# A change to a kernel

A Trainium2 kernel in raw Bass. Each change is traced through the code before it is run; then its result is given, and at the end why.

## The inputs

From the reference program:

~~~python
D_MODEL = 1024
BATCH = 1
SEQ = 256
DEPTH = 2
MEM_LEN = 256
EPS = 1e-6
N_A = DEPTH // 2
N_B = DEPTH - N_A
SSM_EXPAND = 2
D_INNER = SSM_EXPAND * D_MODEL
SSM_HEADDIM = 64
SSM_HEADS = D_INNER // SSM_HEADDIM
SSM_GROUPS = 4
SSM_HPG = SSM_HEADS // SSM_GROUPS
D_STATE = 128
D_CONV = 4
SSD_CHUNK = 256
CONV_DIM = D_INNER + 2 * SSM_GROUPS * D_STATE
IN_PROJ_DIM = D_INNER + CONV_DIM + SSM_HEADS
ATT_HEADS = 16
ATT_HEADDIM = D_MODEL // ATT_HEADS
MOBA_BLOCK = 256
MOBA_TOPK = 3
Q_CHUNK = 64
REL_BUCKETS = 32
REL_MAX_DIST = 128
MEM_HEADS = 4
MEM_HEADDIM = D_MODEL // MEM_HEADS
D_FF = -(-8 * D_MODEL // (3 * 256)) * 256
SEQ_ALIGN = 256
kernel_name = 'yoco_ssd_moba_hybrid'
_drawn_inputs = setup_inputs
def setup_inputs(seed: int = 0) -> dict:
    key = jax.random.key(seed)
    ks = jax.random.split(key, 32)
    f32 = jnp.float32
    D = D_MODEL
    def nrm(k, shape, fan_in):
        return jax.random.normal(k, shape, f32) * (fan_in ** -0.5)
    def gain(k, shape):
        return 1.0 + 0.05 * jax.random.normal(k, shape, f32)
    dt0 = jnp.exp(jax.random.uniform(ks[7], (N_A, SSM_HEADS), f32)
                  * (math.log(0.1) - math.log(0.001)) + math.log(0.001))
    dt0 = jnp.maximum(dt0, 1e-4)
    return {
        'x': jax.random.normal(ks[0], (BATCH, SEQ, D), f32),
        'mem': jax.random.normal(ks[1], (BATCH, MEM_LEN, D), f32),
        'mix_pre_g': gain(ks[2], (DEPTH, D)),
        'mix_post_g': gain(ks[3], (DEPTH, D)),
        'ssm_w_in': nrm(ks[4], (N_A, D, IN_PROJ_DIM), D),
        'ssm_conv_w': nrm(ks[5], (N_A, D_CONV, CONV_DIM), D_CONV),
        'ssm_conv_b': 0.01 * jax.random.normal(ks[6], (N_A, CONV_DIM), f32),
        'ssm_dt_bias': dt0 + jnp.log(-jnp.expm1(-dt0)),
        'ssm_a_log': jnp.log(jax.random.uniform(ks[8], (N_A, SSM_HEADS), f32, 1.0, 16.0)),
        'ssm_d': gain(ks[9], (N_A, SSM_HEADS)),
        'ssm_norm_g': gain(ks[10], (N_A, D_INNER)),
        'ssm_w_out': nrm(ks[11], (N_A, D_INNER, D), D_INNER),
        'kv_norm_g': gain(ks[12], (D,)),
        'w_kv': nrm(ks[13], (D, 2 * D), D),
        'moba_w_q': nrm(ks[14], (N_B, D, D), D),
        'moba_w_o': nrm(ks[15], (N_B, D, D), D),
        'rel_bias': 0.5 * jax.random.normal(ks[16], (REL_BUCKETS, ATT_HEADS), f32),
        'mem_norm_g': gain(ks[17], (D,)),
        'mem_pre_g': gain(ks[18], (DEPTH, D)),
        'mem_post_g': gain(ks[19], (DEPTH, D)),
        'mem_w_q': nrm(ks[20], (DEPTH, D, D), D),
        'mem_w_kv': nrm(ks[21], (DEPTH, D, 2 * D), D),
        'mem_w_o': nrm(ks[22], (DEPTH, D, D), D),
        'ffn_pre_g': gain(ks[23], (DEPTH, D)),
        'ffn_post_g': gain(ks[24], (DEPTH, D)),
        'ffn_w_gu': nrm(ks[25], (DEPTH, D, 2 * D_FF), D),
        'ffn_w_down': nrm(ks[26], (DEPTH, D_FF, D), D_FF),
    }
def setup_inputs(seed=0):
    import zlib
    import numpy as np
    out = dict(_drawn_inputs(seed))
    spreads = {}
    factors = {'ssm_conv_b': 4.614}
    for name, (base, spread) in spreads.items():
        noise = np.random.default_rng([zlib.crc32(name.encode()), seed]).standard_normal(out[name].shape)
        drawn = base * np.exp(spread * noise) if base else spread * noise
        out[name] = jnp.asarray(drawn.astype(out[name].dtype))
    for name, factor in factors.items():
        out[name] = (out[name] * factor).astype(out[name].dtype)
    return out
~~~

## The kernel

This version passes the check below. Parts that the changes do not touch are left out, as marked.

~~~python
import math
from contextlib import ExitStack
import concourse.bass as bass
from concourse import mybir
F32, F32R, BF16 = mybir.dt.float32, mybir.dt.float32r, mybir.dt.bfloat16
ALU = mybir.AluOpType
ACT = mybir.ActivationFunctionType
AX = mybir.AxisListType
P = 128
D = 1024
S = 256
ST = S // P
KD = D // P
EPS = 1e-6
DI = 2 * D
SSM_HEADS, SSM_GROUPS, NSTATE, HD = 32, 4, 128, 64
XT = DI // P
CONV = DI + 2 * SSM_GROUPS * NSTATE
CT = CONV // P
GT = XT // SSM_GROUPS
TAPS = 4
DFF = 2816
FT = DFF // P
AH = 16
MH = 4
BUCKETS, MAX_DIST = 32, 128
SLOTS = 4
UNIT = 2048
TC = UNIT // KD
MR = UNIT // D
NEG = -1e30
G_ROW, D_ROW = 32, 64
CAUS = P + S
C_ID, C_TRI, C_CAUS, C_HOT, C_END = 0, P, P + S, 2 * P + S, 2 * P + 2 * S
MOBA_UNITS = [(name, i) for i in range(D // TC) for name in ("mk", "mv")]
KIND = {"xbc": "T", "z": "T", "w_out": "M", "k0": "T", "v0": "V", "q0": "T", "wo0": "M", "gu0": "T", "down0": "M",
        "mq": "T", "mk": "T", "mv": "V", "mo": "M", "k1": "T", "v1": "V", "q1": "T", "wo1": "M", "gu1": "T", "down1": "M"}
PIECES = [
    ("xbc", 0, CONV // TC), ("z", 0, DI // TC), ("k0", 0, D // TC), ("v0", 0, 2), ("w_out", 0, XT // MR), ("v0", 2, 2),
    ("q0", 0, D // TC), ("wo0", 0, KD // MR), ("k1", 0, 2), ("gu0", 0, 2 * DFF // TC), ("down0", 0, FT // MR), ("k1", 2, 2),
    ("mq", 0, D // TC), ("v1", 0, 1), *[(name, i, 1) for name, i in MOBA_UNITS], ("v1", 1, 1), ("mo", 0, KD // MR), ("v1", 2, 2),
    ("q1", 0, D // TC), ("wo1", 0, KD // MR), ("gu1", 0, 2 * DFF // TC), ("down1", 0, FT // MR),
]
HEAD = 4
LAG = 2
WARM = [4, 2, 2]
BLAG = 1
CB_STEP = 2
SSD_FILLS = {0: ("k0", 0, 0), 2: ("k0", 0, 1), 3: ("k0", 1, 0), 5: ("k0", 1, 1), 6: ("k0", 2, 0), 8: ("k0", 2, 1),
             9: ("k0", 3, 0), 11: ("k0", 3, 1), 12: ("v0", 0, 0), 14: ("v0", 0, 1), 16: ("v0", 1, 0), 17: ("v0", 1, 1)}
U = {}
NAME_OF = []
for _name, _first, _count in PIECES:
    for _i in range(_first, _first + _count):
        U[(_name, _i)] = len(NAME_OF)
        NAME_OF.append((_name, _i))
NUNITS = len(NAME_OF)
SSD_SPLITS = {}
for _step, (_name, _i, _half) in SSD_FILLS.items():
    if _half == 0:
        SSD_SPLITS[_step], SSD_SPLITS[_step + 1] = (U[(_name, _i)] + 2, 0), (U[(_name, _i)] + 2, 1)
def freed_by(name, i):
    if name == "params" or name == "xbc":
        return "dve"
    if name in ("gu0", "gu1"):
        return "dve"
    return "act"
BANKED = [("params", 0)] + [n for n in NAME_OF if KIND[n[0]] != "M" and not (n[0] == "gu1" and n[1] < HEAD)]
V_OF = {n: v for v, n in enumerate(BANKED)}
FREED = []
_n = {"act": 0, "dve": 0}
for _name, _i in BANKED:
    _e = freed_by(_name, _i)
    _n[_e] += 1
    FREED.append((_e, _n[_e]))
def reversed_last(ap):
    dims = [list(d) for d in ap.ap]
    step, n = dims[-1]
    dims[-1] = [-step, n]
    return bass.AP(ap.tensor, ap.offset + step * (n - 1), dims)
def program(nc, A, out):
    bias_rows = nc.dram_tensor("bias_rows", [AH, 3 * P], F32).ap()
    def row_tiles(w, k0, k, c0, c):
        return w[k0 * P:(k0 + k) * P, c0:c0 + c].rearrange("(k p) n -> p k n", p=P)
    w_in = A["ssm_w_in"][0]
# ... lines 86 to 107 left out
    with ExitStack() as ctx:
        at = [16512]
        def place(name, shape, dtype, offset=None):
            size = math.prod(shape[1:]) * (2 if dtype == BF16 else 4)
            where = at[0] if offset is None else offset
            if offset is None:
                at[0] += -(-size // 32) * 32
            return nc.alloc_sbuf_tensor_at(name, shape, dtype, offset=where)
        def sem(name):
            return ctx.enter_context(nc.semaphore(name))
        hi = place("w_hi", [P, SLOTS, UNIT], F32R)
        raw_at = at[0]
        raw = place("w_raw", [P, SLOTS, UNIT], F32)
        lo = place("w_lo", [P, SLOTS, UNIT], F32R, raw_at)
# ... lines 122 to 124 left out
        memT_hi = place("memT_hi", [P, KD, S], F32R)
        memT_lo = place("memT_lo", [P, KD, S], F32R)
# ... lines 127 to 135 left out
        stats = place("stats", [P, 6, 32], F32)
        gT = place("gT", [P, XT], F32)
        dT = place("dT", [P, XT], F32)
        small = place("small", [P, 8], F32)
        eps_col, one_col = small[:, 0:1], small[:, 1:2]
        phase = -(-at[0] // 128) * 128
        PHASE = 49152
# ... lines 143 to 169 left out
        def shared(name, shape, dtype, offset):
            t = place(name, shape, dtype, scratch + offset)
            return t, offset + math.prod(shape[1:]) * (2 if dtype == BF16 else 4)
# ... lines 173 to 198 left out
        bank = ctx.enter_context(nc.psum_tensor("bank", [P, 8, 512], F32))
        msum = [bank[:, 4 + 2 * t:6 + 2 * t, :].rearrange("p b n -> p (b n)") for t in range(ST)]
        w_loaded = [sem(f"w_loaded{s}") for s in range(SLOTS)]
        w_hi_done = sem("w_hi_done")
        w_lo_done = sem("w_lo_done")
        head_half = sem("head_half")
        w_used = sem("w_used")
        m_quarter = sem("m_quarter")
        t_out = {"act": sem("t_out_act"), "dve": sem("t_out_dve")}
# ... lines 208 to 217 left out
        sum_ready = sem("sum_ready")
        stat_ready = sem("stat_ready")
# ... lines 220 to 230 left out
        brow_mm, brow_ready, brow_stored = sem("brow_mm"), sem("brow_ready"), sem("brow_stored")
# ... lines 232 to 249 left out
            def __init__(self, eng, s):
                self.eng, self.sem, self.n = eng, s, 0
            def mark(self, ins):
                ins.then_inc(self.sem, 1)
                self.n += 1
            def wait(self, i=0, per=0):
                self.eng.wait_ge(self.sem, self.n + i * per if per else self.n)
        TURN_GAIN = [A["mix_pre_g"][0], A["mem_norm_g"], A["mem_pre_g"][0], A["ffn_pre_g"][0],
                     A["mix_pre_g"][1], A["kv_norm_g"], A["mem_pre_g"][1], A["ffn_pre_g"][1]]
        POST_GAIN = [A["mix_post_g"][0], A["mem_post_g"][0], A["ffn_post_g"][0],
                     A["mix_post_g"][1], A["mem_post_g"][1], A["ffn_post_g"][1]]
        POST_TURN = [2, 3, 4, 6, 7, None]
        M_OF_POST = ["w_out", "wo0", "down0", "mo", "wo1", "down1"]
        def stat_col(n, t, after):
            return 4 + 4 * n + (2 * t + after if POST_TURN[n] is not None else t)
        def sums_in(c, half):
            return c + 1 if c < 4 else 2 * (c - 4) + 5 + half
        def last_unit(name):
            return max(u for (n, _), u in U.items() if n == name)
        def units_ahead(n):
            last = last_unit(M_OF_POST[n])
            return last + (2 if last + 1 < NUNITS and NAME_OF[last + 1][0] == "gu1" else 3)
        def added(k):
            return (GT - 1) * (k // GT) + k % GT
        def every_row(row):
            return bass.AP(row.tensor, row.offset, [[0, P]] + [list(d) for d in row.ap])
# ... lines 276 to 278 left out
            def load(u):
                name, i = NAME_OF[u]
                if u >= SLOTS:
                    sp.wait_ge(w_used, u - SLOTS + 1)
                src = unit_source(name, i)
                dst = raw[:, u % SLOTS, :].rearrange("p (k n) -> p k n", n=src.shape[-1])
                sp.dma_start(dst, src).then_inc(w_loaded[u % SLOTS], 16)
# ... lines 286 to 358 left out
        def _(pe):
            ident = const[:, C_ID:C_ID + P]
            tri_ones = const[:, C_TRI:C_TRI + S]
            def product(dst, passes, first, last):
                for n, (a, b) in enumerate(passes):
                    ins = pe.matmul(dst, a, b, start=first and n == 0, stop=last and n == len(passes) - 1,
                                    skip_group_check=True)
                return ins
# ... lines 367 to 386 left out
            def first_unit():
# ... lines 388 to 409 left out
                for k in range(KD):
                    for c in range(2):
                        if c == 0 and k == 0:
                            pe.wait_ge(first_lo, 1)
                        if c == 0 and k == KD // 2:
                            pe.wait_ge(w_lo_done, 1)
                        cols = slice(k * TC + c * P, k * TC + (c + 1) * P)
                        ins = pe.matmul(bank[:, 0, c * S:(c + 1) * S], lo[:, 0, cols], actT_hi[:, k, :],
                                        start=False, stop=k == KD - 1, skip_group_check=True)
                return ins
            def pair_unit(u, b, i=0, per=0):
                slot = u % SLOTS
                pe.wait_ge(w_hi_done, i * per + (u + 1) if per else u + 1)
                for c in range(2):
                    for k in range(KD):
                        cols = slice(k * TC + c * P, k * TC + (c + 1) * P)
                        pe.matmul(bank[:, b + c, :], hi[:, slot, cols], actT[:, k].rearrange("p e n -> p (e n)"), start=k == 0, stop=False,
                                  skip_group_check=True)
                pe.wait_ge(w_lo_done, i * per + (u + 1) if per else u + 1)
                for c in range(2):
                    for k in range(KD):
# ... lines 431 to 433 left out
                return ins
            def v_products(slot, b, act, w, halves, first=False, last=False, rows=range(KD)):
                for t in halves:
                    for k in rows:
                        cols = slice(k * TC, (k + 1) * TC)
                        ins = pe.matmul(bank[:, b, t * TC:(t + 1) * TC], act[:, k, t * P:(t + 1) * P], w[:, slot, cols],
                                        start=first and t == halves[0] and k == 0, stop=last and k == KD - 1, skip_group_check=True)
                return ins
            def v_unit(u, b, act_hi, act_lo, halves=range(2)):
                pe.wait_ge(w_hi_done, u + 1)
                v_products(u % SLOTS, b, act_hi, hi, halves, first=True)
                v_products(u % SLOTS, b, act_lo, hi, halves)
                pe.wait_ge(w_lo_done, u + 1)
                return v_products(u % SLOTS, b, act_hi, lo, halves, last=True)
            def banked(name, i, act_hi, act_lo, free=None):
                u, v = U[(name, i)], V_OF[(name, i)]
                e, n = free or FREED[v - 2]
                pe.wait_ge(t_out[e], n)
                if name in ("gu0", "gu1"):
                    pair_unit(u, 2 - i % 2 * 2).then_inc(w_used, 1)
                    return
                f = t_unit if KIND[name] == "T" else v_unit
                f(u, v % 2, act_hi, act_lo).then_inc(w_used, 1)
            def fill(name, *units):
                for i in units:
                    banked(name, i, memT_hi, memT_lo)
            def fill_half(name, i, half):
                u, v = U[(name, i)], V_OF[(name, i)]
                if half == 0:
                    e, n = FREED[v - 2]
                    pe.wait_ge(t_out[e], n)
                f = t_unit if KIND[name] == "T" else v_unit
                ins = f(u, v % 2, memT_hi, memT_lo, [half])
                if half:
                    ins.then_inc(w_used, 1)
            def loop_t(name, first, iters):
                u0, v0 = U[(name, first)], V_OF[(name, first)]
                d0 = FREED[v0][1] - 1
                with pe.Fori(0, iters) as i:
                    for j in range(5):
                        if j == 1:
                            e, n = FREED[v0 - 1]
                            pe.wait_ge(t_out[e], n)
                        if j:
                            pe.wait_ge(t_out["dve"], i * 4 + (d0 + j - 1))
                        if j < 4:
                            pair_unit(u0 + j, 2 - j % 2 * 2, i, 4).then_inc(w_used, 1)
            def m_part(name, act_hi, act_lo, ready, last_y=None):
                n = last_unit(name) - U[(name, 0)] + 1
                def part(i, t, half, r):
                    u, k = U[(name, i)], i * MR + r
                    ah, al = act_hi[:, k, t * P:(t + 1) * P], act_lo[:, k, t * P:(t + 1) * P]
                    cols = slice(r * D + half * 512, r * D + half * 512 + 512)
                    wh, wl = hi[:, u % SLOTS, cols], lo[:, u % SLOTS, cols]
                    return product(bank[:, 4 + 2 * t + half, :], [(ah, wh), (ah, wl), (al, wh)], k == 0, k == n * MR - 1)
                for i in range(n - 2):
                    ready(i)
                    pe.wait_ge(w_lo_done, U[(name, i)] + 1)
                    for t in range(ST):
                        if t and i == 0 and last_y:
                            last_y()
                        for r in range(MR):
                            for half in range(2):
                                ins = part(i, t, half, r)
                    ins.then_inc(w_used, 1)
                for t in range(ST):
                    for half in range(2):
                        for i in (n - 2, n - 1):
                            if t == 0 and half == 0:
                                ready(i)
                                pe.wait_ge(w_lo_done, U[(name, i)] + 1)
                            for r in range(MR):
                                ins = part(i, t, half, r)
                            if t and half:
                                ins.then_inc(w_used, 1)
                        if not (t and half):
                            ins.then_inc(m_quarter, 1)
            def turn(k, name=None, i=0, tokens=range(ST)):
                for t in tokens:
                    if name:
# ... lines 514 to 524 left out
            def wo1_products(i, tokens, halves, rows=range(MR)):
                u = U[("wo1", i)]
                for t in tokens:
                    for r in rows:
                        k = i * MR + r
                        ah, al = actT_hi[:, k, t * P:(t + 1) * P], actT_lo[:, k, t * P:(t + 1) * P]
                        for half in halves:
                            cols = slice(r * D + half * 512, r * D + half * 512 + 512)
                            wh, wl = hi[:, u % SLOTS, cols], lo[:, u % SLOTS, cols]
                            ins = product(bank[:, 4 + 2 * t + half, :], [(ah, wh), (ah, wl), (al, wh)], k == 0, k == KD - 1)
                return ins
# ... lines 536 to 548 left out
            def turn_done(k):
                pe.wait_ge(turn_lo, 4 * k + 4)
            def warm(n):
                with pe.Fori(0, n):
                    for _ in range(4):
                        pe.matmul(bank[:, 2, 0:S], cum3[:, 0:P], cum3[:, 0:S], start=True, stop=True, skip_group_check=True)
# ... lines 555 to 564 left out
            def steps():
                pe.wait_ge(dtw_lo_done, 1)
                for k in range(KD):
                    ins = product(bank[0:SSM_HEADS, 6, 0:S],
                                  [(dtw_hi[:, k, :], actT_hi[:, k, :]), (dtw_hi[:, k, :], actT_lo[:, k, :]), (dtw_lo[:, k, :], actT_hi[:, k, :])],
                                  k == 0, k == KD - 1)
                ins.then_inc(dt_mm, 1)
            def steps_turned():
                pe.wait_ge(dt_copied, 1)
                for t in range(ST):
                    ins = pe.transpose(bank[:, 7, t * SSM_HEADS:(t + 1) * SSM_HEADS], dt_heads[0:SSM_HEADS, t * P:(t + 1) * P],
                                       ident[0:SSM_HEADS, 0:SSM_HEADS])
                ins.then_inc(dt_turned, 1)
# ... lines 578 to 583 left out
            with pe.Fori(0, 2) as i:
                for j in range(4):
                    if j == 2:
                        pe.wait_ge(t_out["dve"], i * 4 + 5)
                    t_unit(4 + j, j, actT_hi, actT_lo, i=i, per=4).then_inc(w_used, 1)
                pe.wait_ge(t_out["dve"], i * 4 + 7)
            def cumulate():
                pe.wait_ge(const_loaded, 16)
                pe.wait_ge(dt_ready, 1)
                e, n = FREED[V_OF[("xbc", CONV // TC - 1)]]
                pe.wait_ge(t_out[e], n)
                adt = adt3[:, :, 0, :]
                product(bank[:, 2, 0:32], [(tri_ones[:, 0:P], adt[:, 0, :])], True, True)
                product(bank[:, 2, 32:64], [(tri_ones[:, P:S], adt[:, 0, :]), (tri_ones[:, 0:P], adt[:, 1, :])], True, True)
                three = [adt3[:, t].rearrange("p n h -> p (n h)") for t in range(ST)]
                product(bank[0:3 * SSM_HEADS, 3, 0:S], [(three[0], tri_ones)], True, False)
                product(bank[0:3 * SSM_HEADS, 3, P:S], [(three[1], tri_ones[:, 0:P])], False, True).then_inc(cum_mm, 1)
            for i in range(DI // TC):
                banked("z", i, actT_hi, actT_lo, FREED[V_OF[("xbc", 9)]] if i < 2 else None)
# ... lines 603 to 617 left out
            def ssd_y(j):
                g = j // GT
                pe.wait_ge(mt_ready, j + 1)
                if j >= 2:
                    pe.wait_ge(y_ready, j - 1)
                for e in range(2):
                    rows = slice(e * HD, (e + 1) * HD)
                    pe.matmul(bank[rows, 3 + j % 2 * 3, 0:S], xtok[:, j % 3, 0, rows], mt[:, j % 3, e, 0:S],
                              start=True, stop=False, skip_group_check=True)
                    ins = pe.matmul(bank[rows, 3 + j % 2 * 3, P:S], xtok[:, j % 3, 1, rows], mt[:, j % 3, e, S:CAUS],
                                    start=False, stop=True, skip_group_check=True)
                ins.then_inc(y_mm, 1)
            def ssd_ssq(g):
                pe.wait_ge(cb_ready, min(g + 3, SSM_GROUPS))
                if g:
                    pe.wait_ge(rs_ready, g)
                pe.wait_ge(ysum_added, (GT - 1) * (g + 1))
                product(bank[:, 2, 0:S], [(tri_ones[:, P:S], ysum[:, g % 2, :])], True, True).then_inc(ssq_mm, 1)
            def ssd_cb(g):
                Bt, Ct = xbc[:, XT + g, :], xbc[:, XT + SSM_GROUPS + g, :]
                product(bank[:, 2, 0:S], [(Bt[:, 0:P], Ct)], True, True)
                product(bank[:, 2, S:CAUS], [(Bt[:, P:S], Ct[:, P:S])], True, True).then_inc(cb_mm, 1)
            pe.wait_ge(brow_ready, 1)
            ssd_cb(0)
            for j in range(XT + LAG):
                if j < XT:
                    g = j // GT
                    if j:
                        pe.wait_ge(xtok_ready, j)
                    for t in range(ST):
                        ins = pe.transpose(bank[:, 7, t * P:(t + 1) * P], xbc[:, j, t * P:(t + 1) * P], ident)
                    ins.then_inc(xtok_mm, 1)
                    for e in range(2):
                        h = 2 * j + e
                        if h >= 2:
                            pe.wait_ge(decay_ready, h - 1)
                        one = sel_bf[:, h:h + 1].broadcast_to([P, P])
                        row = bank[:, 4 + h % 2, 0:CAUS]
                        pe.matmul(row, one, cum3[:], start=True, stop=False, skip_group_check=True)
                        diagonal = row.rearrange("p (b n) -> p b n", n=P)[:, 0:3:2, :]
                        pe.matmul(diagonal, id_bf[:], mask_bf[:], start=False, stop=True, skip_group_check=True).then_inc(row_mm, 1)
                    if j % GT == CB_STEP and g + 1 < SSM_GROUPS:
                        pe.wait_ge(cb_ready, g + 1)
                        if g > 1:
                            pe.wait_ge(rs_ready, g - 1)
                        ssd_cb(g + 1)
                if j < XT:
                    if j in SSD_FILLS:
                        fill_half(*SSD_FILLS[j])
                if LAG <= j < XT + LAG:
                    ssd_y(j - LAG)
                if j >= XT and j in SSD_FILLS:
                    fill_half(*SSD_FILLS[j])
                if j > LAG + 1 and (j - LAG - 2) % GT == GT - 1:
                    ssd_ssq((j - LAG - 2) // GT)
            def w_out_ready(i):
                if i == 0:
                    pe.wait_ge(xtok_ready, XT)
                if i == 2:
                    ssd_ssq(SSM_GROUPS - 1)
                pe.wait_ge(y_lo_done, i * MR // GT + 1)
            m_part("w_out", y_hi, y_lo, w_out_ready, last_y=lambda: pe.wait_ge(y_ready, XT))
            turn(2, "v0", 2)
            def memory_attention(layer):
                h0 = layer * MH
                query = f"q{layer}"
                def scores(h):
                    for name, i in ((f"k{layer}", 3), (f"v{layer}", 3), (query, h))[0 if h == 0 else 2:]:
                        e, n = FREED[V_OF[(name, i)]]
                        pe.wait_ge(t_out[e], n)
                    b = 4 + h % 2
                    if h >= 2:
                        pe.wait_ge(a_exp, h0 + h - 1)
                    for t in range(ST):
                        for kk in range(2):
                            ins = pe.matmul(bank[:, b, t * S:(t + 1) * S], qT[:, 2 * h + kk, t * P:(t + 1) * P],
                                            memK[:, 2 * h + kk, :], start=kk == 0, stop=kk == 1, skip_group_check=True)
                    ins.then_inc(a_mm, 1)
# ... lines 696 to 723 left out
            def qkv(name):
                for i in range(4):
                    banked(name, i, actT_hi, actT_lo)
            def feed_forward():
                loop_t("gu0", 0, 5)
                for i in (20, 21):
                    banked("gu0", i, actT_hi, actT_lo)
                m_part("down0", hT_hi, hT_lo, lambda i: pe.wait_ge(h_lo, i + 1))
            def head_turn(t):
                pe.wait_ge(head_up, 2 * t + 2)
                for c in range(HEAD):
                    ins = pe.transpose(bank[:, 4 + t, c * P:(c + 1) * P], hval[:, c // 2, t, c % 2 * P:(c % 2 + 1) * P], ident)
                ins.then_inc(head_turned, 1)
# ... lines 737 to 755 left out
                def first_tokens_low(i):
                    pe.wait_ge(w_lo_done, u0 + i + 1)
                    return v_products((u0 + i) % SLOTS, (2, 3, 0, 1)[i], actT_hi, lo, [0], last=i > 0)
# ... lines 759 to 796 left out
                def ready(i):
                    if i < HEAD // 2:
                        pe.wait_ge(head_lo, ST)
                    else:
                        pe.wait_ge(h_lo, FT // 2 + i - HEAD // 2 + 1)
# ... lines 802 to 816 left out
            for s in range(pairs + BLAG + 1):
# ... lines 818 to 821 left out
                if s < pairs:
                    for name in ("mq", "mk"):
                        e, n = FREED[V_OF[(name, s // 2)]]
                        pe.wait_ge(t_out[e], n)
                    if s:
                        pe.wait_ge(b_read, s)
# ... lines 828 to 843 left out
                if s > BLAG:
                    p = s - BLAG - 1
                    pe.wait_ge(b_probT, p + 1)
                    e, n = FREED[V_OF[("mv", p // 2)]]
                    pe.wait_ge(t_out[e], n)
                    if p >= 2:
                        pe.wait_ge(b_lo, p - 1)
# ... lines 851 to 863 left out
        def _(act):
            own = Own(act, act_step)
            done = [0]
            def hi_unit(u, i=0, per=0):
                count = 16 * (u // SLOTS + 1)
                act.wait_ge(w_loaded[u % SLOTS], i * 16 + count if per else count)
                act.activation(hi[:, u % SLOTS, :], raw[:, u % SLOTS, :], ACT.Copy).then_inc(w_hi_done, 1)
            def hi_part(u, part):
                assert u == done[0]
                cols = slice(part * UNIT // 2, (part + 1) * UNIT // 2)
                if part == 0 or u == 0:
                    act.wait_ge(w_loaded[u % SLOTS], 16 * (u // SLOTS + 1))
                ins = act.activation(hi[:, u % SLOTS, cols], raw[:, u % SLOTS, cols], ACT.Copy)
                if part:
                    ins.then_inc(w_hi_done, 1)
                    done[0] += 1
            def hi_upto(u):
                while done[0] <= min(u, NUNITS - 1):
                    hi_unit(done[0])
                    done[0] += 1
            def statistic_halves(c, t, src, *ready):
                first, first_mean = small[:, 2 + t:3 + t], small[:, 4 + t:5 + t]
                for half, (s, count) in enumerate(ready):
                    cols = slice(half * 512, half * 512 + 512)
                    act.wait_ge(s, count)
                    act.activation(ntmp[:, t, cols], src[:, cols], ACT.Square,
                                   accum_out=stats[:, 0, c:c + 1] if half else first).then_inc(sum_ready, 1)
                    act.wait_ge(sum_ready, sums_in(c, half))
                    if half == 0:
                        own.mark(act.activation(first_mean, first, ACT.Identity, bias=eps_col, scale=1.0 / D))
                own.wait()
                own.mark(act.activation(stats[:, 1, c:c + 1], stats[:, 0, c:c + 1], ACT.Ln, bias=first_mean, scale=1.0 / D))
                own.wait()
                act.activation(stats[:, 2, c:c + 1], stats[:, 1, c:c + 1], ACT.Exp, scale=-0.5).then_inc(stat_ready, 1)
            def statistic(c, t, src):
                act.activation(ntmp[:, t, :], src, ACT.Square, accum_out=stats[:, 0, c:c + 1]).then_inc(sum_ready, 1)
                act.wait_ge(sum_ready, c + 1)
                own.mark(act.activation(stats[:, 1, c:c + 1], stats[:, 0, c:c + 1], ACT.Ln, bias=eps_col, scale=1.0 / D))
                own.wait()
                act.activation(stats[:, 2, c:c + 1], stats[:, 1, c:c + 1], ACT.Exp, scale=-0.5).then_inc(stat_ready, 1)
            def turn(k, dst, tokens=range(ST)):
                for t in tokens:
                    for half in range(2):
                        act.wait_ge(turned, 4 * k + 2 * t + half + 1)
                        act.activation(dst[:, half * 4:half * 4 + 4, t * P:(t + 1) * P],
                                       bank[:, 4 + 2 * t + half, :].rearrange("p (q n) -> p q n", n=P),
                                       ACT.Copy).then_inc(turn_hi, 1)
            def tiles(b):
                return bank[:, b, :].rearrange("p (c n) -> p c n", n=S)
            def copy_out(name, i):
                u, v = U[(name, i)], V_OF[(name, i)]
                act.wait_ge(w_used, u + 1)
                src = tiles(v % 2)
                dst = {"mq": mqT, "mk": mkT, "mv": mV, "k0": memK, "k1": memK, "v0": memV, "v1": memV, "q0": qT, "q1": qT}[name]
                if name == "mq":
                    src = bank[:, v % 2, :].rearrange("p (c n) -> p c n", n=P)
                    dst = reversed_last(mqT[:].rearrange("p k (t n) -> p (k t) n", n=P)[:, 4 * i:4 * i + 4, :])
                elif KIND[name] == "V":
                    dst = dst[:, :, i * TC:(i + 1) * TC]
                else:
                    dst = dst[:, 2 * i:2 * i + 2, :]
                act.activation(dst, src, ACT.Copy).then_inc(t_out["act"], 1)
            def copies(name, *units):
                for i in units:
                    hi_upto(U[(name, i)] + 2)
                    copy_out(name, i)
            def m_part(name):
                hi_upto(last_unit(name) + (name != "wo1"))
            def head_cast(u):
                assert u == done[0]
                act.wait_ge(w_loaded[u % SLOTS], 16 * (u // SLOTS + 1))
                act.activation(hi[:, u % SLOTS, 0:UNIT // 2], raw[:, u % SLOTS, 0:UNIT // 2], ACT.Copy).then_inc(head_half, 1)
                done[0] += 1
            def norms_ahead():
                act.preload_act_table_set("natural_log_exp_and_others")
                last = last_unit("wo1")
                statistic_halves(stat_col(4, 0, 0), 0, msum[0], (m_quarter, 13), (m_quarter, 14))
                statistic_halves(stat_col(4, 0, 1), 0, x[:, 0, :], (x_ready, 17), (x_ready, 18))
                hi_upto(last + 1)
                turn(7, actT_hi, [0])
                hi_upto(last + 2)
                statistic_halves(stat_col(4, 1, 0), 1, msum[1], (m_quarter, 15), (w_used, last + 1))
                hi_upto(last + 3)
                head_cast(last + 4)
                statistic_halves(stat_col(4, 1, 1), 1, x[:, 1, :], (x_ready, 19), (x_ready, 20))
            def norms(n):
                act.preload_act_table_set("natural_log_exp_and_others")
                last = last_unit(M_OF_POST[n])
                statistic_halves(stat_col(n, 0, 0), 0, msum[0], (m_quarter, 3 * n + 1), (m_quarter, 3 * n + 2))
                hi_upto(last + 2)
                if POST_TURN[n] is not None:
                    statistic_halves(stat_col(n, 0, 1), 0, x[:, 0, :], (x_ready, 4 * n + 1), (x_ready, 4 * n + 2))
                statistic_halves(stat_col(n, 1, 0), 1, msum[1], (m_quarter, 3 * n + 3), (w_used, last + 1))
                if POST_TURN[n] is not None:
                    turn(POST_TURN[n], actT_hi, [0])
                    statistic_halves(stat_col(n, 1, 1), 1, x[:, 1, :], (x_ready, 4 * n + 3), (x_ready, 4 * n + 4))
                if units_ahead(n) > last + 2:
                    hi_upto(units_ahead(n))
# ... lines 962 to 973 left out
            def silu_conv(i, j):
                act.wait_ge(t_out["dve"], i * 4 + (j + 2))
                act.activation(xbc[:, bass.ds(i * 8 + 2 * j, 2), :], conv_acc[:, j % 2], ACT.Silu).then_inc(conv_silu, 1)
# ... lines 977 to 991 left out
            for i in range(DI // TC):
                hi_upto(U[("z", i)] + 2)
                if i == 1:
                    act.wait_ge(dt_mm, 1)
                    act.activation(dt_heads[0:SSM_HEADS, :], bank[0:SSM_HEADS, 6, 0:S], ACT.Copy).then_inc(dt_copied, 1)
                act.wait_ge(w_used, U[("z", i)] + 1)
                act.activation(z[:, 2 * i:2 * i + 2, :], tiles(V_OF[("z", i)] % 2), ACT.Silu).then_inc(t_out["act"], 1)
                if i == 2:
                    act.preload_act_table_set("natural_log_exp_and_others")
# ... lines 1001 to 1004 left out
                    own.mark(act.activation(dtc[:, 2], dtc[:, 1], ACT.Abs))
                    own.wait()
                    own.mark(act.activation(dtc[:, 3], dtc[:, 2], ACT.Exp, scale=-1.0))
                    own.wait()
                    act.activation(dtc[:, 4], dtc[:, 3], ACT.Ln, bias=one_col)
                    act.activation(dt_row[:, 1, :], dt_row[:, 1, :], ACT.Exp).then_inc(dt_logged, 1)
                    act.wait_ge(dt_ready, 1)
                    act.activation(dtc[:, 3], dtc[:, 4], ACT.Ln).then_inc(dt_ln, 1)
                    act.preload_act_table_set("silu_and_others")
                if i == 4:
# ... lines 1015 to 1018 left out
            def copy_cb(g):
                act.wait_ge(cb_mm, g + 1)
                act.activation(cbT[:, g % 2, :], bank[:, 2, 0:CAUS], ACT.Copy).then_inc(cb_ready, 1)
            act.preload_act_table_set("natural_log_exp_and_others")
            copy_cb(0)
            for j in range(XT + LAG + 3):
                c = j - LAG
                if j < XT:
# ... lines 1027 to 1031 left out
                    for h in (2 * j, 2 * j + 1):
                        act.wait_ge(row_mm, h + 1)
                        row, decay = bank[:, 4 + h % 2, :], mt[:, j % 3, h % 2, :]
                        act.activation(decay[:, 0:S], row[:, 0:S], ACT.Exp, bias=dtc[:, 7, 0, h:h + 1])
                        act.activation(decay[:, S:CAUS], row[:, S:CAUS], ACT.Exp, bias=dtc[:, 7, 1, h:h + 1]).then_inc(decay_ready, 1)
                    if j % GT == CB_STEP and g + 1 < SSM_GROUPS:
                        copy_cb(g + 1)
                if c == XT + 1:
                    hi_upto(U[("w_out", 3)])
                if c > 1 and c % GT == 1:
                    act.wait_ge(ssq_mm, c // GT)
                    own.mark(act.activation(rs[:, 0, :], bank[:, 2, 0:S], ACT.Ln, bias=eps_col, scale=1.0 / (GT * P)))
                    own.wait()
                    act.activation(rs[:, 1, :], rs[:, 0, :], ACT.Exp, scale=-0.5).then_inc(rs_ready, 1)
                if c > 2 and c % GT == 2:
                    g = c // GT - 1
                    act.wait_ge(yn_ready, g + 1)
                    act.activation(y_hi[:, g * GT:(g + 1) * GT, :], z[:, g * GT:(g + 1) * GT, :], ACT.Copy).then_inc(y_hi_done, 1)
                if j in SSD_SPLITS:
                    hi_part(*SSD_SPLITS[j])
                if j in SSD_FILLS:
                    name, i, half = SSD_FILLS[j]
                    if half:
                        if name == "k0" and i == 0:
                            act.wait_ge(brow_stored, 16)
                        copy_out(name, i)
            m_part("w_out")
            norms(0)
            copy_out("v0", 2)
            turn(2, actT_hi, [1])
            copy_out("v0", 3)
            def memory_attention(layer):
                copies(f"q{layer}", 0)
                for s in range(MH + 3):
                    if s + 1 < MH:
                        copies(f"q{layer}", s + 1)
                    if s < MH:
                        n, b = layer * MH + s, 4 + s % 2
# ... lines 1070 to 1085 left out
            def feed_forward(layer):
# ... lines 1087 to 1089 left out
                def head_silu(t, p):
                    act.wait_ge(*((w_used, u0 + 2 * p + 1) if t else (head_mm, 2 * p + 1)))
                    b = (5, 7)[p] if t else (2, 0)[p]
                    act.activation(gate[:, p, t, :], bank[:, b, t * TC:(t + 1) * TC], ACT.Silu).then_inc(head_gate, 1)
                def head_copy(t):
                    act.wait_ge(head_turned, t + 1)
                    act.activation(hT_hi[:, 0:HEAD, t * P:(t + 1) * P], bank[:, 4 + t, :].rearrange("p (c n) -> p c n", n=P),
                                   ACT.Copy).then_inc(head_hi, 1)
# ... lines 1098 to 1109 left out
                def unit(j, i, per, tile):
                    hi_unit(u0 + 3 + j, i, per)
                    if j % 2 == 0:
                        act.wait_ge(t_out["dve"], i * 4 + (d0 + j + 1) if per else d0 + j + 1)
                        act.activation(gate[:, j // 2 % 2], gate[:, j // 2 % 2], ACT.Silu).then_inc(gate_ready, 1)
                    else:
                        act.wait_ge(h_ready, i * 2 + (g0 + j // 2 + 1) if per else g0 + j // 2 + 1)
                        act.activation(hT_hi[:, tile, :], hval[:, j // 2 % 2], ACT.Copy).then_inc(h_hi, 1)
# ... lines 1118 to 1186 left out
        def _(dve):
            own = Own(dve, dve_step)
            done = [0]
            def lo_unit(u, i=0, per=0):
                dve.wait_ge(w_hi_done, i * 4 + (u + 1) if per else u + 1)
                s = u % SLOTS
                dve.tensor_tensor(lo[:, s, :], raw[:, s, :], hi[:, s, :].bitcast(F32), ALU.subtract).then_inc(w_lo_done, 1)
            def lo_part(u, part):
                assert u == done[0]
                cols = slice(part * UNIT // 2, (part + 1) * UNIT // 2)
                s = u % SLOTS
                if part == 0 and u:
                    dve.wait_ge(w_hi_done, u + 1)
                elif u == 0:
                    dve.wait_ge((first_hi, w_hi_done)[part], 1)
                ins = dve.tensor_tensor(lo[:, s, cols], raw[:, s, cols], hi[:, s, cols].bitcast(F32), ALU.subtract)
                if part:
                    ins.then_inc(w_lo_done, 1)
                    done[0] += 1
                elif u == 0:
                    ins.then_inc(first_lo, 1)
            def lo_upto(u):
                while done[0] <= min(u, NUNITS - 1):
                    lo_unit(done[0])
                    done[0] += 1
            def tiles(b):
                return bank[:, b, :].rearrange("p (c n) -> p c n", n=S)
            def inverse_rms(c, gains=None):
                total, _, r, v, step, result = [stats[:, n, c:c + 1] for n in range(6)]
                t = (c - 4) % 4 // 2 if c < 24 else c - 24
                total0, v0 = small[:, 2 + t:3 + t], small[:, 6 + t:7 + t]
                dve.wait_ge(sum_ready, sums_in(c, 0))
                if c < 4:
                    own.mark(dve.tensor_scalar(v, total, -0.5 / D, -0.5 * EPS, ALU.mult, ALU.add))
                else:
                    own.mark(dve.tensor_scalar(v0, total0, -0.5 / D, -0.5 * EPS, ALU.mult, ALU.add))
                    if gains:
                        gains(0)
                    dve.wait_ge(sum_ready, sums_in(c, 1))
                    own.wait()
                    own.mark(dve.tensor_scalar(v, total, -0.5 / D, v0, ALU.mult, ALU.add))
                    if gains:
                        gains(1)
                own.wait()
                dve.wait_ge(stat_ready, c + 1)
                own.mark(dve.scalar_tensor_tensor(out=step, in0=r, scalar=v, in1=r, op0=ALU.mult, op1=ALU.mult))
                own.wait()
                own.mark(dve.tensor_scalar(result, step, 1.5, r, ALU.add, ALU.mult))
                own.wait()
            def normalise(k, c, t, src, fresh=True):
                if fresh:
                    inverse_rms(c)
                if t == 0:
                    dve.wait_ge(*((pre_loaded, 16 * k) if k else (pre_first, 2)))
                for half in range(2):
                    cols = slice(half * 512, half * 512 + 512)
                    dve.scalar_tensor_tensor(out=ntmp[:, t, cols], in0=src[:, t, cols], scalar=stats[:, 5, c:c + 1],
                                             in1=pre_row[:, cols] if k else bank[:, half, :], op0=ALU.mult, op1=ALU.mult).then_inc(u_ready, 1)
            def turn(k, dst_hi, dst_lo, tokens=range(ST)):
                for t in tokens:
                    for half in range(2):
                        dve.wait_ge(turn_hi, 4 * k + 2 * t + half + 1)
                        part = (slice(None), slice(half * 4, half * 4 + 4), slice(t * P, (t + 1) * P))
                        dve.tensor_tensor(dst_lo[part], bank[:, 4 + 2 * t + half, :].rearrange("p (q n) -> p q n", n=P),
                                          dst_hi[part].bitcast(F32), ALU.subtract).then_inc(turn_lo, 1)
            def m_part(name):
                lo_upto(last_unit(name) + (name != "wo1"))
            def head_cast(u):
                cols = slice(UNIT // 2, UNIT)
                dve.wait_ge(w_loaded[u % SLOTS], 16 * (u // SLOTS + 1))
                dve.wait_ge(w_hi_done, u)
                dve.tensor_copy(hi[:, u % SLOTS, cols], raw[:, u % SLOTS, cols]).then_inc(w_hi_done, 1)
            def update(n):
                for t in range(ST):
# ... lines 1261 to 1263 left out
                    def gains(half):
                        cols = slice(half * 512, half * 512 + 512)
                        own.mark(dve.tensor_tensor(ntmp[:, t, cols], bank[:, 4 + 2 * t + half, :], post_row[:, cols], ALU.mult))
# ... lines 1267 to 1271 left out
                    for half in range(2):
                        cols = slice(half * 512, half * 512 + 512)
                        dve.scalar_tensor_tensor(out=x[:, t, cols], in0=ntmp[:, t, cols], scalar=stats[:, 5, c:c + 1],
                                                 in1=x[:, t, cols], op0=ALU.mult, op1=ALU.add).then_inc(x_ready, 1)
                    if t and POST_TURN[n] not in (None, 7):
                        turn(POST_TURN[n], actT_hi, actT_lo, [0])
# ... lines 1278 to 1287 left out
            def fills(name, *units):
                for i in units:
                    lo_upto(U[(name, i)] + 2)
            dve.memset(cum3[:], 0.0).then_inc(zeros_made, 1)
            own.mark(dve.memset(ones_row[:], 1.0))
            own.wait()
            dve.memset(first_row[:], 0.0).then_inc(row_cleared, 1)
            dve.memset(par_rows[:], 0.0).then_inc(par_cleared, 1)
# ... lines 1296 to 1319 left out
            def steps_biased():
                dve.wait_ge(dt_turned, 1)
                dve.wait_ge(rows_loaded, 64)
                own.mark(dve.memset(brows[:, S:3 * P], NEG))
                bias_row = dt_row[:, 0:1, :].broadcast_to([P, ST, SSM_HEADS])
                dt_raw = bank[:, 7, 0:ST * SSM_HEADS].rearrange("p (t h) -> p t h", t=ST)
                dve.tensor_tensor(dtc[:, 1], dt_raw, bias_row, ALU.add).then_inc(dt_biased, 1)
# ... lines 1327 to 1466 left out
                def head_value(t, p):
                    dve.wait_ge(*((w_used, u0 + 2 * p + 2) if t else (head_mm, 2 * p + 2)))
                    dve.wait_ge(head_gate, 2 * t + p + 1)
                    b = (6, 1)[p] if t else (3, 1)[p]
                    dve.tensor_tensor(hval[:, p, t, :], bank[:, b, t * TC:(t + 1) * TC], gate[:, p, t, :], ALU.mult).then_inc(head_up, 1)
                def head_rest(t):
                    dve.wait_ge(head_hi, t + 1)
                    part = (slice(None), slice(0, HEAD), slice(t * P, (t + 1) * P))
                    dve.tensor_tensor(hT_lo[part], bank[:, 4 + t, :].rearrange("p (c n) -> p c n", n=P), hT_hi[part].bitcast(F32),
                                      ALU.subtract).then_inc(head_lo, 1)
# ... lines 1477 to 1593 left out
_INS = ["x", "mem", "mix_pre_g", "mix_post_g", "ssm_w_in", "ssm_conv_w", "ssm_conv_b", "ssm_dt_bias", "ssm_a_log",
        "ssm_d", "ssm_norm_g", "ssm_w_out", "kv_norm_g", "w_kv", "moba_w_q", "moba_w_o", "rel_bias", "mem_norm_g",
        "mem_pre_g", "mem_post_g", "mem_w_q", "mem_w_kv", "mem_w_o", "ffn_pre_g", "ffn_post_g", "ffn_w_gu", "ffn_w_down"]
def kernel(**inputs):
# ... lines 1598 to 1604 left out
    A = {}
    for name in _INS + ["consts"]:
        a = arrays[f"in_{name}_dram"]
        A[name] = nc.dram_tensor(f"in_{name}_dram", a.shape, _mybir.dt.from_np(a.dtype), kind="ExternalInput").ap()
    out = nc.dram_tensor("out_0_dram", (1, S, D), F32, kind="ExternalOutput").ap()
# ... lines 1610 to 1613 left out
~~~

## The check

Each version is built for the chip and then run in the instruction-level simulator with its race detector on. The run must end, and the outputs must be finite and agree with the reference within bounds. A version can fail by a data race, a semaphore race, a deadlock, NaN or inf, wrong values, a read of memory that it has not written, or a refusal by the build. The simulator fills memory that was never written with NaN and refuses most reads of bytes that still belong to an earlier tile.

## Change 1, to the kernel above

~~~diff
--- before.py
+++ after.py
@@ -882,19 +882,12 @@
                     hi_unit(done[0])
                     done[0] += 1
             def statistic_halves(c, t, src, *ready):
-                first, first_mean = small[:, 2 + t:3 + t], small[:, 4 + t:5 + t]
+                first = small[:, 2 + t:3 + t]
                 for half, (s, count) in enumerate(ready):
                     cols = slice(half * 512, half * 512 + 512)
                     act.wait_ge(s, count)
                     act.activation(ntmp[:, t, cols], src[:, cols], ACT.Square,
                                    accum_out=stats[:, 0, c:c + 1] if half else first).then_inc(sum_ready, 1)
-                    act.wait_ge(sum_ready, sums_in(c, half))
-                    if half == 0:
-                        own.mark(act.activation(first_mean, first, ACT.Identity, bias=eps_col, scale=1.0 / D))
-                own.wait()
-                own.mark(act.activation(stats[:, 1, c:c + 1], stats[:, 0, c:c + 1], ACT.Ln, bias=first_mean, scale=1.0 / D))
-                own.wait()
-                act.activation(stats[:, 2, c:c + 1], stats[:, 1, c:c + 1], ACT.Exp, scale=-0.5).then_inc(stat_ready, 1)
             def statistic(c, t, src):
                 act.activation(ntmp[:, t, :], src, ACT.Square, accum_out=stats[:, 0, c:c + 1]).then_inc(sum_ready, 1)
                 act.wait_ge(sum_ready, c + 1)
@@ -1214,24 +1207,28 @@
             def inverse_rms(c, gains=None):
                 total, _, r, v, step, result = [stats[:, n, c:c + 1] for n in range(6)]
                 t = (c - 4) % 4 // 2 if c < 24 else c - 24
-                total0, v0 = small[:, 2 + t:3 + t], small[:, 6 + t:7 + t]
+                total0, sum0, v0 = small[:, 2 + t:3 + t], small[:, 4 + t:5 + t], small[:, 6 + t:7 + t]
+                root = D ** 0.5
                 dve.wait_ge(sum_ready, sums_in(c, 0))
                 if c < 4:
                     own.mark(dve.tensor_scalar(v, total, -0.5 / D, -0.5 * EPS, ALU.mult, ALU.add))
                 else:
-                    own.mark(dve.tensor_scalar(v0, total0, -0.5 / D, -0.5 * EPS, ALU.mult, ALU.add))
+                    own.mark(dve.tensor_scalar(sum0, total0, D * EPS, None, ALU.add))
+                    own.mark(dve.tensor_scalar(v0, total0, -0.5 * root, -0.5 * root * D * EPS, ALU.mult, ALU.add))
                     if gains:
                         gains(0)
                     dve.wait_ge(sum_ready, sums_in(c, 1))
                     own.wait()
-                    own.mark(dve.tensor_scalar(v, total, -0.5 / D, v0, ALU.mult, ALU.add))
+                    own.mark(dve.tensor_scalar(r, total, sum0, -0.5, ALU.add, ALU.mult))
+                    own.mark(dve.tensor_scalar(v, total, -0.5 * root, v0, ALU.mult, ALU.add))
                     if gains:
                         gains(1)
                 own.wait()
-                dve.wait_ge(stat_ready, c + 1)
+                if c < 4:
+                    dve.wait_ge(stat_ready, c + 1)
                 own.mark(dve.scalar_tensor_tensor(out=step, in0=r, scalar=v, in1=r, op0=ALU.mult, op1=ALU.mult))
                 own.wait()
-                own.mark(dve.tensor_scalar(result, step, 1.5, r, ALU.add, ALU.mult))
+                own.mark(dve.tensor_scalar(result, step, 1.5 * (root if c >= 4 else 1.0), r, ALU.add, ALU.mult))
                 own.wait()
             def normalise(k, c, t, src, fresh=True):
                 if fresh:
~~~

### Trace

1. The diff, in order.
 - `statistic_halves`, first hunk: drops `first_mean`, the ACT wait on `sum_ready`, the Identity, Ln and Exp activations, and the `stat_ready` increment. Touches `small[:, 4+t]`, `stats` rows 1 and 2, ACT's `own` count and `stat_ready`.
 - `inverse_rms`, names: adds `sum0` = `small[:, 4+t:5+t]` and `root = D ** 0.5` = 32.
 - `inverse_rms`, `c >= 4` first half: adds a write of `sum0`; `v0` is rescaled by `root` and D.
 - `inverse_rms`, `c >= 4` second half: adds a DVE write of `r` (`stats[:, 2, c]`); `v` is rescaled.
 - `inverse_rms`, tail: the `stat_ready` wait is kept only for `c < 4`; the constant of `result` becomes 48 for `c >= 4`.

2. Removed waits on ACT. Can DVE now see `sum_ready` out of step? ACT alone raises it in the printed code: four by `statistic`, then two per column. `sums_in(4, 0)` = 5, `sums_in(4, 1)` = 6, `sums_in(5, 0)` = 7, and a middle column c = 14 gives 25 and 26. For post n the columns run 4+4n, 5+4n, 6+4n, 7+4n, the same order in `norms` and `norms_ahead`. The Trainium skill's ScalarE/PSUM pages state that ScalarE's queue is strict FIFO, and each increment rides on its producing Square, so values 5 and 6 mean half 0 and half 1 in turn. Half 1's Square writes `stats[:, 0, c]` and other columns of `ntmp`, so it needs nothing from half 0. The self-wait protected only the reader `first_mean`, which is gone as well.

3. `stat_ready`. Does anyone still wait for counts above 4? `statistic` raises it once for each of c = 0..3. The printed waiter is `dve.wait_ge(stat_ready, c + 1)`, now under `if c < 4`, so it asks for 1 to 4. All are met. The left-out lines of `update` might wait on it too; nothing printed shows that, and nothing is guessed. ACT's `own.n` is counted as marks are made, so dropping marks drops the expected values with them.

4. `small[:, 4+t]` ownership. The previous writer on ACT is deleted; DVE is now the sole printed writer and reader of columns 4 and 5. `small` is `[P, 8]`, and columns 6 and 7 belong to `v0`, so there is no overlap. For c = 24 and 25, t = 0 and 1; for c = 6 and 7, t = (2)//2 = 1 and (3)//2 = 1. In range.

5. Does DVE read `sum0` too early? The Trainium skill's VectorE page warns that a same-engine statistic used as a scalar operand can be read stale without a wait. Here `own.mark(... sum0 ...)` and `own.mark(... v0 ...)` are both followed by `own.wait()` before `tensor_scalar(r, total, sum0, ...)`. `r` and `v` are marked and the next `own.wait()` precedes `step`. `step` is waited before `result`. Every new read-after-write is closed.

6. Can ACT overwrite `total0` while DVE still reads it? For c = 4 then c = 5 (both t = 0), ACT's second pass waits `x_ready` 1. That is raised by DVE's `x` update, after `inverse_rms(4)` has waited for both readers of `total0`. For c = 5 then c = 8, ACT waits `m_quarter` of the next post, downstream of the turned activations that come from `normalise`. Ordered.

7. Operands. `tensor_scalar(sum0, total0, D * EPS, None, ALU.add)` has one scalar and one op. The others mix an fp32 immediate with a `[P, 1]` fp32 pointer, the form the unchanged `tensor_scalar(result, step, 1.5, r, ...)` also uses. All lie in SBUF across 128 partitions. Nothing printed makes them illegal.

8. Arithmetic. What should `r` be? Let Sg = total0 + total + D·EPS. Then `v0` = -16·(total0 + D·EPS), and `v` = -16·total + v0 = -16·Sg. `step` = r·v·r and `result` = (step + 48)·r. If r = Sg^-0.5, then `step` = -16 and `result` = 32/√Sg = 1/√(mean + EPS), the wanted value. So the rescaling by `root` presumes an inverse square root in `r`.

9. What does `r` actually receive? The line is `dve.tensor_scalar(r, total, sum0, -0.5, ALU.add, ALU.mult)`, that is (total + sum0)·(-0.5) = -0.5·Sg. The exponent -0.5 is applied as a factor. No other printed line writes `stats[:, 2, c]` for c >= 4, since ACT's Exp is deleted.

10. Numbers for c = 4 (post n = 0). `msum` is a projection of group-normalised values by weights drawn at fan-in scale, so its elements are about 1 and Sg is about 1024. `r` is about -512 and `v` about -16384. `step` is about 8.4e6 times -512, or -4.3e9. `result` is about 2.2e12 where 1 was wanted. The row of `x` gains about 2e12 per element: finite, but wildly wrong.

11. Numbers for c = 5, the statistic of the updated `x[:, 0, :]`. Each square is about 5e24, Sg about 5e27, still finite. `r` is about -2.5e27 and `v` about -8e28. In `scalar_tensor_tensor` the first product r·v is about 2e56, above fp32's 3.4e38, so it is inf. `step` becomes -inf and `result` = (-inf + 48)·(-2.5e27) = +inf. `normalise(2, ...)` multiplies `x` by inf, and in `turn` the low part subtracts inf from inf, giving NaN.

12. Could that be washed out before the output? `actT_lo` feeds the query product, whose result goes through attention and `wo0` into `update`, which adds it to `x`. NaN in a row's sum makes its `result` NaN, and `x` keeps it through every later residual. The output is not finite.

13. Weighing. No ordering, slot or semaphore fault appears in the printed lines. The certain fault, on every schedule, is `r` computed by a multiplication. Its first trace is wrong finite values at c = 4, but one statistic later fp32 overflows, so inf and then NaN should reach the output. Forecast: failure by NaN or inf, with plain wrong values the nearest alternative.

Verdict before the run: it produces NaN or inf (chance of passing: 2 in 100).

### Result

The version produced NaN or inf.

~~~text
NonfiniteError: stats_64 has 128 nonfinite elements, 100%
~~~

## Trying a fix

Steps 9 to 11 found this fault: `r` takes -0.5 as a factor, so overflow follows one statistic later. The message names `stats_64`, with all 128 elements nonfinite, one per partition. The repair tried here raises `total + sum0` to -0.5, at the only line that writes `r` for `c >= 4`.

~~~diff
--- before.py
+++ after.py
@@ -1220,5 +1220,5 @@
                     dve.wait_ge(sum_ready, sums_in(c, 1))
                     own.wait()
-                    own.mark(dve.tensor_scalar(r, total, sum0, -0.5, ALU.add, ALU.mult))
+                    own.mark(dve.tensor_scalar(r, total, sum0, -0.5, ALU.add, ALU.pow))
                     own.mark(dve.tensor_scalar(v, total, -0.5 * root, v0, ALU.mult, ALU.add))
                     if gains:
~~~

With `ALU.pow`, `r` is the inverse root of the whole sum plus `D * EPS`, `step` is about -16 and `result` about 32 times `r`, the wanted inverse RMS. Operands, marks and waits stay the same, so no new ordering risk enters. The risks left are a refusal of `ALU.pow`, which no printed line uses, and a race that the early NaN hid. Both weigh little against the restored arithmetic. Chance of passing: 90 in 100.

The patched version was refused by the build.

~~~text
DOES NOT COMPILE: (TensorScalarPtr: I-7501)Source Kernel "kernel:"File "kernel.py",line 1222 [INTERNAL_ERROR] [NCC_IXCG864] ISA check failed
 6# 0x0000561062F2B59B in bin/walrus_driver
[cut]
~~~

### A second try, on top of the first

The first try's cause stands, but its patch fell short: the build refuses it before any value is computed, so the arithmetic went untested. The message names `TensorScalarPtr` at line 1222, which by the diff's numbering is the write of `r`, and says `ISA check failed`; the rest is cut. `ALU.pow` on that line is the likely offender; the message gives no finer reason. This repair supplies the inverse root on DVE with ordinary operations. Read as an integer, the sum's fp32 pattern times -0.5 plus 1597463007 is the pattern of an inverse root within about 3.5 per cent. Newton steps, `r` times `1.5 + step / root`, sharpen it; since `v` is -16 times the sum, `step / root` is -0.5 times the sum times `r` squared. This keeps Ln and Exp off ACT.

~~~diff
--- before.py
+++ after.py
@@ -1220,5 +1220,5 @@
                     dve.wait_ge(sum_ready, sums_in(c, 1))
                     own.wait()
-                    own.mark(dve.tensor_scalar(r, total, sum0, -0.5, ALU.add, ALU.pow))
+                    own.mark(dve.tensor_scalar(r, total, sum0, None, ALU.add))
                     own.mark(dve.tensor_scalar(v, total, -0.5 * root, v0, ALU.mult, ALU.add))
                     if gains:
@@ -1227,4 +1227,15 @@
                 if c < 4:
                     dve.wait_ge(stat_ready, c + 1)
+                else:
+                    bits = r.bitcast(mybir.dt.int32)
+                    own.mark(dve.tensor_scalar(bits, bits, -0.5, 1597463007.0, ALU.mult, ALU.add))
+                    own.wait()
+                    for _ in range(2):
+                        own.mark(dve.scalar_tensor_tensor(out=step, in0=r, scalar=v, in1=r, op0=ALU.mult, op1=ALU.mult))
+                        own.wait()
+                        own.mark(dve.tensor_scalar(step, step, 1.0 / root, 1.5, ALU.mult, ALU.add))
+                        own.wait()
+                        own.mark(dve.tensor_tensor(r, r, step, ALU.mult))
+                        own.wait()
                 own.mark(dve.scalar_tensor_tensor(out=step, in0=r, scalar=v, in1=r, op0=ALU.mult, op1=ALU.mult))
                 own.wait()
~~~

Two added Newton steps cut the seed's error from about 3.5e-2 to 2e-3 and 5e-6; the existing last step brings it to fp32 rounding. Rounding the integer pattern in fp32 only perturbs the seed slightly. Each dependent operation has its own mark and wait. The new risks are the int32 view with fp32 immediates, and a race that the early failures hid; the arithmetic itself is ordinary multiply and add. Chance of passing: 83 in 100.

The patched version passed the check.

The run confirms that the build accepts the int32 view and that the results stay within bounds; it was not run on a chip. The patch cures the fault and keeps Ln and Exp off ACT for `c >= 4`; `statistic` still uses them for `c < 4`. It gives up a single-operation inverse root for seven operations more on DVE per statistic, each with a mark and a wait. Whether two added Newton steps are the fewest that pass was not tested. No other printed place carries the slip.

## Why change 1 failed

The trace's cause holds. Before the change, the deleted `ACT.Exp` with `scale=-0.5`, taken of an Ln, gave `r` its inverse square root for `c >= 4`. The deciding rule, that `ALU.mult` multiplies, comes from the code. The Trainium skill's VectorE page gives FP32 internal compute, so a chip would overflow too.

The first try showed a second obstacle: the right exponent in `tensor_scalar(r, total, sum0, -0.5, ALU.add, ALU.pow)` does not build. The refusal does not say whether `ALU.pow` itself or its pairing with a `[P, 1]` scalar was at fault. The second try removed both, so it does not tell them apart. It needs only multiply and add, with a Newton step pulling a rough inverse root towards the true one.

The trace in hindsight. The forecast was right. Step 9 decided it, and steps 10 and 11 carry the sizes to the overflow; recounted, they hold. Step 2 is false in "The self-wait protected only the reader `first_mean`": the half 1 wait on `sum_ready` also guarded the deleted Ln's read of `stats[:, 0, c:c + 1]`. That Ln is gone too, so the conclusion survives. Step 2 also names the ScalarE page for strict FIFO, which the PSUM and TensorE pages state, and its columns 4+4n to 7+4n hold for n = 0 to 4 only: for n = 5 `stat_col` gives 24 and 25, still in order.

Step 7 is false in "The others mix an fp32 immediate with a `[P, 1]` fp32 pointer": the new `v0` line takes two immediates, as the old one did. Its "unchanged" `result` line is also changed, though only in the constant. The operands as changed are legal, but with `ALU.pow` as the second operation of the `r` line the build refused them.

Steps 3 and 6 lean on left-out lines of `update`, and step 12 on left-out attention lines. The message names no output, so it does not show the NaN of steps 11 and 12 reaching one. The patched version still leaves out the ACT waits that the change removed, keeps the `c < 4` limit on `stat_ready`, and passes, which agrees with the trace's finding that no ordering fault is present.

To carry over. When an inverse square root moves from ACT's Ln and Exp to DVE, check that the new operations really compute the power -0.5 of the sum, and do not merely multiply the sum by -0.5, by putting one typical sum through the formula; then check that the build accepts the operations used.
